# A change to a kernel

A Trainium2 kernel in raw Bass for eight cores. Each change is traced through the code before it is run; then its result is given, and at the end why.

## The inputs

From the reference program:

~~~python
D_MODEL = 1024
BATCH = 8
SEQ = 4096
DEPTH = 4
CHUNK = 64
MEM_TOKENS = 256
N_EVEN = (DEPTH + 1) // 2
N_ODD = DEPTH // 2
HGRN_HEADS = 4
HGRN_DK = 128
HGRN_DV = 128
HGRN_KEY = HGRN_HEADS * HGRN_DK
HGRN_VAL = HGRN_HEADS * HGRN_DV
SSD_HEADS = 8
SSD_HEADDIM = 64
SSD_DINNER = SSD_HEADS * SSD_HEADDIM
SSD_GROUPS = 2
SSD_STATE = 128
SSD_CONV = 4
SSD_CONV_CH = SSD_DINNER + 2 * SSD_GROUPS * SSD_STATE
AB_SPLIT_SIZES = (HGRN_KEY, HGRN_KEY, HGRN_VAL, HGRN_VAL, SSD_DINNER, SSD_CONV_CH, SSD_HEADS)
AB_IN = sum(AB_SPLIT_SIZES)
AB_OUT = HGRN_VAL + SSD_DINNER
CONF_KERNEL = 31
XATTN_HEADS = 4
XATTN_HD = D_MODEL // XATTN_HEADS
D_FF = 4 * D_MODEL
EPS = 1e-6
kernel_name = "hybrid_hgrn2_ssd_conformer_trunk"
def setup_inputs(seed: int = 0) -> dict:
    key = jax.random.key(seed)
    ks = iter(jax.random.split(key, 64))
    f32 = jnp.float32
    def nrm(shape, scale):
        return jax.random.normal(next(ks), shape, f32) * scale
    def gain(shape):
        return 1.0 + 0.02 * jax.random.normal(next(ks), shape, f32)
    D = D_MODEL
    dt0 = jnp.exp(jax.random.uniform(next(ks), (N_EVEN, SSD_HEADS), f32) * (jnp.log(0.1) - jnp.log(0.001)) + jnp.log(0.001))
    return {
        "x": nrm((BATCH, SEQ, D), 1.0),
        "mem": nrm((BATCH, MEM_TOKENS, D), 1.0),
        "mem_norm_w": gain((D,)),
        "norm_mix_w": gain((DEPTH, D)),
        "ab_w_in": nrm((N_EVEN, D, AB_IN), D ** -0.5),
        "hgrn_lb_logits": nrm((N_EVEN, HGRN_KEY), 0.5),
        "hgrn_out_norm_w": gain((N_EVEN, HGRN_VAL)),
        "ssd_conv_w": nrm((N_EVEN, SSD_CONV, SSD_CONV_CH), SSD_CONV ** -0.5),
        "ssd_conv_b": nrm((N_EVEN, SSD_CONV_CH), 0.02),
        "ssd_dt_bias": dt0 + jnp.log(-jnp.expm1(-dt0)),
        "ssd_a_log": jnp.log(jax.random.uniform(next(ks), (N_EVEN, SSD_HEADS), f32, 1.0, 16.0)),
        "ssd_d": gain((N_EVEN, SSD_HEADS)),
        "ssd_norm_w": gain((N_EVEN, SSD_DINNER)),
        "ab_w_out": nrm((N_EVEN, AB_OUT, D), AB_OUT ** -0.5),
        "cv_w_pw1": nrm((N_ODD, D, 2 * D), D ** -0.5),
        "cv_b_pw1": nrm((N_ODD, 2 * D), 0.02),
        "cv_w_dw": nrm((N_ODD, CONF_KERNEL, D), CONF_KERNEL ** -0.5),
        "cv_b_dw": nrm((N_ODD, D), 0.02),
        "cv_ln_w": gain((N_ODD, D)),
        "cv_ln_b": nrm((N_ODD, D), 0.02),
        "cv_w_pw2": nrm((N_ODD, D, D), D ** -0.5),
        "cv_b_pw2": nrm((N_ODD, D), 0.02),
        "norm_xattn_w": gain((DEPTH, D)),
        "xattn_wq": nrm((DEPTH, D, D), D ** -0.5),
        "xattn_wk": nrm((DEPTH, D, D), D ** -0.5),
        "xattn_wv": nrm((DEPTH, D, D), D ** -0.5),
        "xattn_wo": nrm((DEPTH, D, D), D ** -0.5),
        "norm_mlp_w": gain((DEPTH, D)),
        "mlp_w1": nrm((DEPTH, D, D_FF), D ** -0.5),
        "mlp_w2": nrm((DEPTH, D_FF, D), D_FF ** -0.5),
        "final_norm_w": gain((D,)),
    }
~~~

## The kernel

This version passes the check below. Parts that the changes do not touch are left out, as marked.

~~~python
import numpy as np
import concourse.bass as bass
import concourse.mybir as mybir
from concourse.bass_utils import run_bass_kernel_spmd
F32 = mybir.dt.float32
BF16 = mybir.dt.bfloat16
ALU = mybir.AluOpType
AF = mybir.ActivationFunctionType
ENGS = ("pe", "act", "dve", "pool", "sp")
D = 1024
T = 4096
TB = 512
NST = T // TB
KC = 8
MEM = 256
DFF = 4096
EPS = 1e-6
AB_IN = 3592
class Op:
    __slots__ = ("eng", "idx", "fn", "deps", "dma_waits", "signal", "val", "dma_sem")
    def __init__(self, eng, idx, fn):
        self.eng = eng
        self.idx = idx
        self.fn = fn
        self.deps = {}
        self.dma_waits = {}
        self.signal = False
        self.val = 0
        self.dma_sem = None
class Prog:
    def __init__(self, nc):
        self.nc = nc
        self.ops = {e: [] for e in ENGS}
        self.seen = {e: {} for e in ENGS}
        self.seen_dma = {e: {} for e in ENGS}
        self.lastw = {}
        self.readers = {}
        self.dma_sems = {}
        self.dma_last = {}
        self.esem = {}
        self.inherit = {}
        self.bufkeys = {}
        self.read_hook = None
        self.pending = []
        self.out_tokens = []
        self.do_schedule = True
        self.gseq = 0
        self.gseq_c = {}
        self.gseq_d = {}
        self.opclk = {}
        self.dmaclk = {}
        self.dma_prev = {}
    @staticmethod
    def _bufname(k):
        return k[0] if isinstance(k, tuple) else k
    def _record(self, op, tok, reads, writes):
        eng = op.eng
        cc = {}
        cd = {}
        def add(t):
            if t is None:
                return
            if t[0] == "c":
                _, se, si = t
                if se == eng and se == "pe":
                    return
                if cc.get(se, -1) < si:
                    cc[se] = si
            else:
                _, sn, val = t
                if cd.get(sn, 0) < val:
                    cd[sn] = val
# ... lines 73 to 89 left out
        for _, kind, a, b in cands:
# ... lines 91 to 125 left out
    DEF_W = {"pe": 256, "act": 384, "dve": 384, "pool": 512, "sp": 0}
    def op(self, eng, fn, reads=(), writes=(), w=None):
        self.pending.append(("c", eng, None, fn, tuple(reads), tuple(writes), w, False))
        if self.read_hook is not None:
            self.read_hook(reads)
    def dma(self, eng, semname, fn, reads=(), writes=(), w=None, is_out=False):
        self.pending.append(("d", eng, semname, fn, tuple(reads), tuple(writes), w, is_out))
    class _Fake:
        def __init__(self):
            self.call = None
        def __getattr__(self, name):
            def f(*a, **k):
                self.call = (name, a, k)
                return self
            return f
    @staticmethod
    def _fsize(ap):
        n = 1
        for d in ap.shape[1:]:
            n *= d
        return n
    ACT_CLS = None
    def _probe(self, fn, want_cls=False):
        fk = Prog._Fake()
        try:
# ... lines 151 to 179 left out
        kind, eng, _, fn, _, _, w, _ = rec
# ... lines 181 to 197 left out
        self.pending = []
# ... lines 199 to 213 left out
    def _schedule(self, recs):
# ... lines 215 to 219 left out
        for i, r in enumerate(recs):
# ... lines 221 to 230 left out
            for k in r[4]:
                readers.setdefault(k, []).append(i)
            for k in r[5]:
                lastw[k] = i
                readers[k] = []
            preds[i].discard(i)
        lastsem = {}
        for i, r in enumerate(recs):
            if r[0] == "d":
                j = lastsem.get(r[2])
                if j is not None:
                    preds[i].add(j)
                lastsem[r[2]] = i
        succs = [[] for _ in range(n)]
        indeg = [0] * n
        for i in range(n):
            indeg[i] = len(preds[i])
            for j in preds[i]:
                succs[j].append(i)
        durs = [self._dur(r) for r in recs]
        acls = [self._probe(r[3], want_cls=True) if r[1] == "act" and r[0] == "c" else None for r in recs]
        cur_cls = [None]
        blevel = [0.0] * n
# ... lines 254 to 267 left out
        LAT = 0.35
# ... lines 269 to 311 left out
        return order
    def _op_now(self, eng, fn, reads=(), writes=()):
        o = Op(eng, len(self.ops[eng]), fn)
        self.ops[eng].append(o)
        tok = ("c", eng, o.idx)
        self._record(o, tok, reads, writes)
        return tok
    def _dma_now(self, eng, semname, fn, reads=(), writes=()):
        if semname not in self.dma_sems:
            self.dma_sems[semname] = [self.nc.alloc_semaphore("d_" + semname), 0]
        ent = self.dma_sems[semname]
        o = Op(eng, len(self.ops[eng]), fn)
        o.dma_sem = ent[0]
        self.ops[eng].append(o)
        self.dma_prev[semname] = ent[1]
        ent[1] += 16
        tok = ("d", semname, ent[1])
        self._record(o, tok, reads, writes)
        return tok
    def collect(self, bufname):
        assert not self.pending
        best = {}
        for k in self.bufkeys.get(bufname, ()):
            toks = list(self.readers.get(k, {}).values())
            if k in self.lastw:
                toks.append(self.lastw[k])
# ... lines 338 to 346 left out
    def final_wait(self, eng, toks):
        self.flush()
        o = Op(eng, len(self.ops[eng]), None)
        self.ops[eng].append(o)
        for t in toks:
            if t[0] == "c":
                if o.deps.get(t[1], -1) < t[2]:
                    o.deps[t[1]] = t[2]
                    self.ops[t[1]][t[2]].signal = True
            else:
                if o.dma_waits.get(t[1], 0) < t[2]:
                    o.dma_waits[t[1]] = t[2]
    def emit(self):
        nc = self.nc
        for e in ENGS:
            if self.ops[e]:
                self.esem[e] = nc.alloc_semaphore("e_" + e)
# ... lines 364 to 372 left out
        with nc.Block() as block:
            for e in ENGS:
                if not self.ops[e]:
                    continue
                def body(eng, e=e):
                    for o in self.ops[e]:
                        waits = [(self.esem[se], self.ops[se][si].val) for se, si in o.deps.items()]
                        waits += [(self.dma_sems[sn][0], val) for sn, val in o.dma_waits.items()]
                        self.n_wait[e] += len(waits)
                        if o.fn is None:
                            for sem, val in waits:
                                eng.wait_ge(sem, val)
                            continue
                        for sem, val in waits[:-1]:
                            eng.wait_ge(sem, val)
                        ins = o.fn(eng)
                        if waits:
                            ins._wait_ge(*waits[-1])
                        if o.dma_sem is not None:
                            ins.then_inc(o.dma_sem, 16)
                        elif o.signal:
                            ins.then_inc(self.esem[e], 1)
                getattr(block, engobj[e])(body)
class Arena:
    def __init__(self, nc, P, base, size):
        self.nc, self.P = nc, P
        self.base, self.size = base, size
        self.top = 0
        self.live = []
        self.freed = []
        self.uid = 0
    def alloc(self, name, shape, dtype):
        self.P.flush()
        self.uid += 1
        nm = f"{name}_{self.uid}"
        esz = 4 if dtype == F32 else 2
        n = 1
        for s in shape[1:]:
            n *= s
        nbytes = (n * esz + 63) // 64 * 64
        off = self.top
        assert off + nbytes <= self.size, f"SBUF arena overflow allocating {name}: {off + nbytes} > {self.size}"
        self.top += nbytes
        self.peak_top = max(getattr(self, "peak_top", 0), self.top)
        h = self.nc.alloc_sbuf_tensor_at(nm, list(shape), dtype, offset=self.base + off)
        toks = []
        for (fo, fn_, ft) in self.freed:
            if fo < off + nbytes and off < fo + fn_:
                toks.extend(ft)
        if toks:
            self.P.inherit[nm] = toks
        self.live.append((nm, off, nbytes))
        return nm, h.ap()
    def mark(self):
        return (self.top, len(self.live))
    def release(self, mark):
        self.P.flush()
        top, nlive = mark
        for (nm, off, nbytes) in self.live[nlive:]:
# ... lines 432 to 435 left out
        if len(self.freed) > 64:
# ... lines 437 to 444 left out
            self.freed = [(lo, hi - lo, list(allt.values()))]
def _cols(v):
    v = np.asarray(v, np.float32)
    return np.ascontiguousarray(v.reshape(-1, 128).T)
def _rep(v):
    v = np.asarray(v, np.float32).reshape(1, -1)
    return np.ascontiguousarray(np.repeat(v, 128, axis=0))
def pack_consts(inp):
    cols = []
    big = []
    off = {}
    cur = [0]
    def add(name, arr):
        off[name] = (cur[0], arr.shape[1])
        cols.append(arr)
        cur[0] += arr.shape[1]
# ... lines 461 to 466 left out
    for e in range(2):
        add(f"lbl{e}", _cols(inp["hgrn_lb_logits"][e]))
        add(f"onw{e}", _cols(inp["hgrn_out_norm_w"][e]))
        cw = np.asarray(inp["ssd_conv_w"][e], np.float32)
        add(f"scw{e}", np.concatenate([_cols(cw[j]) for j in range(4)], axis=1))
        add(f"scb{e}", _cols(inp["ssd_conv_b"][e]))
        add(f"dtb{e}", _rep(inp["ssd_dt_bias"][e]))
        add(f"alog{e}", _rep(inp["ssd_a_log"][e]))
        big.append((f"dsk{e}", _rep(np.repeat(np.asarray(inp["ssd_d"][e], np.float32), 64))))
        big.append((f"snw{e}", _rep(inp["ssd_norm_w"][e])))
    for o in range(2):
        add(f"bpw1{o}", _cols(inp["cv_b_pw1"][o]))
        wd = np.asarray(inp["cv_w_dw"][o], np.float32)
        add(f"wdw{o}", np.concatenate([_cols(wd[j]) for j in range(31)], axis=1))
        add(f"bdw{o}", _cols(inp["cv_b_dw"][o]))
        add(f"lnw{o}", _cols(inp["cv_ln_w"][o]))
        add(f"lnb{o}", _cols(inp["cv_ln_b"][o]))
        add(f"bpw2{o}", _cols(inp["cv_b_pw2"][o]))
    off["_nsmall"] = (cur[0], 0)
    for name, arr in big:
        add(name, arr)
    return np.ascontiguousarray(np.concatenate(cols, axis=1)), off
def struct_consts():
    p = np.arange(128)[:, None]
    j = np.arange(128)[None, :]
    ident = (p == j).astype(np.float32)
    tri = (p <= j).astype(np.float32)
    scanmask = np.ones((128, 512), np.float32)
    scanmask[:, ::64] = 0.0
    ones = np.ones((128, 128), np.float32)
    arr = np.concatenate([ident, tri, scanmask, ones], axis=1)
    off = {"ident": (0, 128), "tri": (128, 128), "scanmask": (256, 512), "ones": (768, 128)}
    return np.ascontiguousarray(arr), off
WEIGHT_NAMES = ["ab_w_in", "ab_w_out", "cv_w_pw1", "cv_w_pw2", "xattn_wq", "xattn_wk", "xattn_wv",
                "xattn_wo", "mlp_w1", "mlp_w2"]
WEIGHT_SHAPES = {"ab_w_in": [2, 1024, 3592], "ab_w_out": [2, 1024, 1024], "cv_w_pw1": [2, 1024, 2048],
# ... lines 503 to 505 left out
class Builder:
    def __init__(self, nc, coff, soff, ncc, nsc):
        self.nc = nc
        self.P = Prog(nc)
        P = self.P
        self.coff, self.soff = coff, soff
        self.xT = nc.dram_tensor("xT", [D, T], F32, kind="ExternalInput").ap()
        self.memT = nc.dram_tensor("memT", [D, MEM], F32, kind="ExternalInput").ap()
        self.cst_d = nc.dram_tensor("consts", [128, ncc], F32, kind="ExternalInput").ap()
        self.sct_d = nc.dram_tensor("sconsts", [128, nsc], F32, kind="ExternalInput").ap()
        self.W = {n: nc.dram_tensor(n, WEIGHT_SHAPES[n], F32, kind="ExternalInput").ap() for n in WEIGHT_NAMES}
        self.yT = nc.dram_tensor("yT", [D, T], F32, kind="ExternalOutput").ap()
        self.scr = [nc.dram_tensor(f"scr{i}", [D, T], F32, kind="Internal").ap() for i in range(2)]
        total = nc.sbuf_bytes_remaining
        nsm = coff["_nsmall"][0]
        self.cst = nc.alloc_sbuf_tensor("cst", [128, nsm], F32).ap()
        self.sct = nc.alloc_sbuf_tensor("sct", [128, nsc], F32).ap()
        self.ones_bf = nc.alloc_sbuf_tensor("ones_bf", [128, 128], BF16).ap()
        self.ident_bf = nc.alloc_sbuf_tensor("ident_bf", [128, 128], BF16).ap()
        self.mask64 = nc.alloc_sbuf_tensor("mask64", [64, 64], F32).ap()
        self.dv = nc.alloc_sbuf_tensor("derived", [128, 64], F32).ap()
        probe = nc.alloc_sbuf_tensor("arena_probe", [128, 16], F32)
        self.arena_base = nc.lookup_mloc(probe).addr + 64
        self.A = Arena(nc, P, self.arena_base, nc.SBUF_PARTITION_SIZE_BYTES - self.arena_base)
        self.banks = [nc.alloc_psum_tensor(f"ps{i}", [128, 512], F32).ap() for i in range(8)]
        self.bank_i = 0
        self.bfhalf = 0
        self.busy = {}
        self.g_i = 0
        self.gbf_i = 0
        P.read_hook = self._on_reads
        self.wsem = 0
        P.dma("sp", "cst", lambda e: e.dma_start(out=self.cst, in_=self.cst_d[:, 0:nsm]), writes=["cst"])
        P.dma("sp", "sct", lambda e: e.dma_start(out=self.sct, in_=self.sct_d), writes=["sct"])
        so = soff
        P.op("dve", lambda e: e.tensor_copy(out=self.ones_bf, in_=self.S("ones")), reads=["sct"], writes=["ones_bf"])
        P.op("dve", lambda e: e.tensor_copy(out=self.ident_bf, in_=self.S("ident")), reads=["sct"], writes=["ident_bf"])
        P.op("dve", lambda e: e.tensor_copy(out=self.mask64, in_=self.sct[0:64, so["tri"][0]:so["tri"][0] + 64]),
             reads=["sct"], writes=["mask64"])
    def C(self, name, lo=0, n=None):
        o, w = self.coff[name]
        if n is None:
            n = w - lo
        return self.cst[:, o + lo:o + lo + n]
    def S(self, name):
        o, w = self.soff[name]
        return self.sct[:, o:o + w]
    def bank(self):
        i = self.bank_i
        self.bank_i = (i + 1) % 5
        return ("ps", i), self.banks[i]
    def _on_reads(self, reads):
        for k in reads:
            if k in self.busy:
                self.busy[k] -= 1
                if self.busy[k] <= 0:
                    del self.busy[k]
    def gbank(self, n_reads=1):
        for d in range(8):
            i = (self.g_i + d) % 8
            if ("ps", i) not in self.busy:
                self.g_i = (i + 1) % 8
                self.busy[("ps", i)] = n_reads
                return ("ps", i), self.banks[i]
        raise RuntimeError("no free PSUM bank")
    def load_w(self, name, wd, kchunks, ncols, colblk=512, c0=0, defer=False):
        nm, w = self.A.alloc(name, [128, kchunks, ncols], BF16)
        src = wd.rearrange("(k p) n -> p k n", p=128)
        nblk = (ncols + colblk - 1) // colblk
        nk = (kchunks + 7) // 8
        def keys(col_lo, col_hi, k=None):
            bl = range(col_lo // colblk, (col_hi - 1) // colblk + 1)
            if k is None:
                return [(nm, b, kk) for b in bl for kk in range(nk)]
            return [(nm, b, k // 8) for b in bl]
        def issue():
            self._issue_w(nm, w, src, kchunks, ncols, colblk, c0, nblk)
        if defer:
            return w, keys, issue
        issue()
        return w, keys
    def _issue_w(self, nm, w, src, kchunks, ncols, colblk, c0, nblk):
        for b in range(nblk):
            lo = b * colblk
            hi = min(ncols, lo + colblk)
            kstep = max(1, min(kchunks, 8))
            for k0 in range(0, kchunks, kstep):
                self.wsem = (self.wsem + 1) % 8
                self.P.dma("pool", f"w{self.wsem}",
                           lambda e, lo=lo, hi=hi, k0=k0, kstep=kstep: e.dma_start(
                               out=w[:, k0:k0 + kstep, lo:hi], in_=src[:, k0:k0 + kstep, c0 + lo:c0 + hi]),
                           writes=[(nm, b, k0 // kstep)])
    def rms_rstd(self, x, xkey, n, sq, sqn, rstd, rstdn, ncols=TB, bankfn=None):
        P = self.P
        kb, ps = self.bank() if bankfn is None else bankfn(1)
        for c in range(n):
            j = c % 2
            P.op("act", lambda e, c=c, j=j: e.activation(out=sq[:, j, 0:ncols], in_=x[:, c, 0:ncols], func=AF.Square),
                 reads=[xkey(c) if callable(xkey) else xkey], writes=[(sqn, j)])
            P.op("pe", lambda e, c=c, j=j: e.matmul(ps[:, 0:ncols], self.ones_bf, sq[:, j, 0:ncols], start=(c == 0), stop=(c == n - 1)),
                 reads=[(sqn, j), "ones_bf"], writes=[kb])
        P.op("act", lambda e: e.activation(out=rstd[:, 0:ncols], in_=ps[:, 0:ncols], func=AF.Ln, scale=1.0 / (n * 128), bias=EPS),
             reads=[kb], writes=[rstdn])
        P.op("act", lambda e: e.activation(out=rstd[:, 0:ncols], in_=rstd[:, 0:ncols], func=AF.Exp, scale=-0.5),
             reads=[rstdn], writes=[rstdn])
    def make_h(self, x, xkey, gain, rstd, rstdn, hT, hTn, ncols=TB):
        for c in range(KC):
            self.P.op("dve", lambda e, c=c: e.scalar_tensor_tensor(
                out=hT[:, c, 0:ncols], in0=x[:, c, 0:ncols], scalar=gain[:, c:c + 1], in1=rstd[:, 0:ncols],
                op0=ALU.mult, op1=ALU.mult), reads=[xkey, rstdn, "cst"], writes=[(hTn, c)])
    def proj(self, ps, kb, w, wkeys, col, hT, hTn, ncols=TB, m=128):
        for k in range(KC):
            self.P.op("pe", lambda e, k=k: e.matmul(ps[0:m, 0:ncols], w[:, k, col:col + m], hT[:, k, 0:ncols],
                                                     start=(k == 0), stop=(k == KC - 1)),
                      reads=wkeys(col, col + m) + [(hTn, k)], writes=[kb])
    def xstore(self, st, c, buf, bufname, sem):
        d = self.dst[c * 128:(c + 1) * 128, st * TB:(st + 1) * TB]
        self.P.dma("sp", sem, lambda e: e.dma_start(out=d, in_=buf), reads=[bufname], writes=[("dr", self.dst_id, st, c)],
                   is_out=(self.dst_id == "y"))
    def begin_stage(self, src, src_id, dst, dst_id):
        self.src, self.src_id, self.dst, self.dst_id = src, src_id, dst, dst_id
        self.mark = self.A.mark()
    def end_stage(self):
        self.peak = getattr(self, "peak", {})
        self.A.release(self.mark)
    def xload_keys(self, st):
        return [("dr", self.src_id, st, c) for c in range(KC)]
    def stage_mlp(self, l, src, src_id, dst, dst_id):
        P, A = self.P, self.A
# ... lines 635 to 637 left out
        xn, xin = A.alloc("xin", [128, KC, TB], F32)
        hn, hT = A.alloc("hT", [128, KC, TB], BF16)
        hidn, hid = A.alloc("hid", [128, 32, TB], BF16)
        sqn, sq = A.alloc("sq", [128, 2, TB], BF16)
        rn, rstd = A.alloc("rstd", [128, TB], F32)
# ... lines 643 to 647 left out
        def ld(st):
            P.dma("sp", "xin0", lambda e, st=st: e.dma_start(out=xin, in_=srcv[:, :, st * TB:(st + 1) * TB]),
                  reads=self.xload_keys(st), writes=[xn])
        ld(0)
        for st in range(NST):
# ... lines 653 to 679 left out
    def stage_final(self, src, src_id, dst, dst_id):
        P, A = self.P, self.A
        self.begin_stage(src, src_id, dst, dst_id)
        xn, xin = A.alloc("xin", [128, 2, KC, TB], F32)
        sqn, sq = A.alloc("sq", [128, 2, TB], BF16)
        rn, rstd = A.alloc("rstd", [128, TB], F32)
        gain = self.C("g_fin")
        srcv = src.rearrange("(c p) t -> p c t", p=128)
        for st in range(NST):
# ... lines 689 to 698 left out
    def stage_xattn(self, l, src, src_id, dst, dst_id):
        P, A = self.P, self.A
# ... lines 701 to 705 left out
        sqn, sq = A.alloc("sq", [128, 2, TB], BF16)
        rn, rstd = A.alloc("rstd", [128, TB], F32)
# ... lines 708 to 715 left out
        self.rms_rstd(mem, mn_, KC, sq, sqn, rstd, rn, ncols=MEM)
# ... lines 717 to 732 left out
        xn, xin = A.alloc("xin", [128, 2, KC, TB], F32)
        hT2 = [A.alloc(f"hT{i}", [128, KC, TB], BF16) for i in range(2)]
# ... lines 735 to 744 left out
        def ld(st):
            b = st % 2
            P.dma("sp", f"xin{b}", lambda e: e.dma_start(out=xin[:, b], in_=srcv[:, :, st * TB:(st + 1) * TB]),
                  reads=self.xload_keys(st), writes=[(xn, b)])
        ld(0)
        for st in range(NST):
# ... lines 751 to 789 left out
            for o in range(KC):
# ... lines 791 to 794 left out
                P.op("dve", lambda e, ps=ps, j=j, o=o, xb=xb: e.tensor_tensor(out=xr[:, j, :], in0=ps, in1=xb[:, o, :], op=ALU.add),
                     reads=[kb, (xn, b)], writes=[(xrn, j)])
                self.xstore(st, o, xr[:, j, :], (xrn, j), f"xrs{j}")
        self.end_stage()
    def stage_conf(self, l, src, src_id, dst, dst_id):
        P, A = self.P, self.A
        o_ = l // 2
        self.begin_stage(src, src_id, dst, dst_id)
        w1, k1 = self.load_w("pw1", self.W["cv_w_pw1"][o_], 8, 2 * D)
        w2, k2 = self.load_w("pw2", self.W["cv_w_pw2"][o_], 8, D)
        NPE = 18
        dgn, dg = A.alloc("diag", [128, NPE * KC, 128], BF16)
        wdw = self.C(f"wdw{o_}")
        for i in range(NPE * KC):
            if i % 2 == 0:
                P.op("dve", lambda e, i=i: e.tensor_scalar(out=dg[:, i, :], in0=self.S("ident"), scalar1=wdw[:, i:i + 1], scalar2=None,
                                                           op0=ALU.mult), reads=["sct", "cst"], writes=[(dgn, i)])
            else:
                P.op("act", lambda e, i=i: e.activation(out=dg[:, i, :], in_=self.S("ident"), func=AF.Copy, scale=wdw[:, i:i + 1]),
                     reads=["sct", "cst"], writes=[(dgn, i)])
        xn, xin = A.alloc("xin", [128, 2, KC, TB], F32)
        hT2 = [A.alloc(f"hT{i}", [128, KC, TB], BF16) for i in range(2)]
        sqn, sq = A.alloc("sq", [128, 2, TB], BF16)
        rn, rstd = A.alloc("rstd", [128, TB], F32)
        ub2 = [A.alloc(f"ubuf{i}", [128, KC, 30 + TB], BF16) for i in range(2)]
        sgn, sg = A.alloc("sig", [128, 2, TB], BF16)
        vbn, vb = A.alloc("vbuf", [128, KC, TB], F32)
        can, cacc = A.alloc("cacc", [128, 4, TB], F32)
        mnn, mean = A.alloc("mean", [128, TB], F32)
        r2n, rs2 = A.alloc("rs2", [128, TB], F32)
        sT2 = [A.alloc("sT", [128, KC, TB], BF16)] * 2
        xrn, xr = A.alloc("xr", [128, 2, TB], F32)
        gain = self.C(f"g_mix{l}")
        bpw1 = self.C(f"bpw1{o_}")
        bdw = self.C(f"bdw{o_}")
        lnw = self.C(f"lnw{o_}")
        lnb = self.C(f"lnb{o_}")
        bpw2 = self.C(f"bpw2{o_}")
        srcv = src.rearrange("(c p) t -> p c t", p=128)
        for c in range(KC):
            P.op("pool", lambda e, c=c: e.memset(ub2[0][1][:, c, 0:30], 0.0), writes=[(ub2[0][0], c)])
        xri = 0
        def ld(st):
            b = st % 2
            P.dma("sp", f"xin{b}", lambda e: e.dma_start(out=xin[:, b], in_=srcv[:, :, st * TB:(st + 1) * TB]),
                  reads=self.xload_keys(st), writes=[(xn, b)])
        ld(0)
        for st in range(NST):
            b = st % 2
            if st + 1 < NST:
                ld(st + 1)
            xb = xin[:, b]
            (hn, hT), (un, ub), (sTn, sT) = hT2[b], ub2[b], sT2[b]
            (unp, ubp) = ub2[1 - b]
            self.rms_rstd(xb, (xn, b), KC, sq, sqn, rstd, rn)
            self.make_h(xb, (xn, b), gain, rstd, rn, hT, hn)
            for c in range(KC):
                kg, psg = self.bank()
                self.proj(psg, kg, w1, k1, D + c * 128, hT, hn)
                j = c % 2
                P.op("act", lambda e, c=c, j=j, psg=psg: e.activation(out=sg[:, j, :], in_=psg, func=AF.Sigmoid,
                                                                      bias=bpw1[:, KC + c:KC + c + 1]),
                     reads=[kg, "cst"], writes=[(sgn, j)])
                ka, psa = self.bank()
                self.proj(psa, ka, w1, k1, c * 128, hT, hn)
                if st > 0:
                    P.op("pool", lambda e, c=c, ub=ub, ubp=ubp: e.tensor_copy(out=ub[:, c, 0:30], in_=ubp[:, c, TB:TB + 30]),
                         reads=[(unp, c)], writes=[(un, c)])
                P.op("dve", lambda e, c=c, j=j, psa=psa, ub=ub: e.scalar_tensor_tensor(
                    out=ub[:, c, 30:30 + TB], in0=psa, scalar=bpw1[:, c:c + 1], in1=sg[:, j, :], op0=ALU.add, op1=ALU.mult),
                    reads=[ka, (sgn, j), "cst"], writes=[(un, c)])
            for g4 in range(KC // 4):
                cs4 = range(g4 * 4, g4 * 4 + 4)
                pbs = {}
                for c in cs4:
                    kb, ps = self.bank()
                    pbs[c] = (kb, ps)
                    for j in range(NPE):
                        P.op("pe", lambda e, c=c, j=j, ps=ps, ub=ub: e.matmul(ps, dg[:, j * KC + c, :], ub[:, c, j:j + TB],
                                                                      start=(j == 0), stop=(j == NPE - 1)),
                             reads=[(dgn, j * KC + c), (un, c)], writes=[kb])
                for c in cs4:
                    aj = c % 4
                    P.op("dve", lambda e, c=c, aj=aj, ub=ub: e.tensor_scalar(out=cacc[:, aj, :], in0=ub[:, c, NPE:NPE + TB],
                                                                      scalar1=wdw[:, NPE * KC + c:NPE * KC + c + 1], scalar2=None, op0=ALU.mult),
                         reads=[(un, c), "cst"], writes=[(can, aj)])
                for j in range(NPE + 1, 31):
                    for c in cs4:
                        aj = c % 4
                        P.op("dve", lambda e, c=c, j=j, aj=aj, ub=ub: e.scalar_tensor_tensor(out=cacc[:, aj, :], in0=ub[:, c, j:j + TB],
                                                                                      scalar=wdw[:, j * KC + c:j * KC + c + 1], in1=cacc[:, aj, :],
                                                                                      op0=ALU.mult, op1=ALU.add),
                             reads=[(un, c), (can, aj), "cst"], writes=[(can, aj)])
                for c in cs4:
                    aj = c % 4
                    kb, ps = pbs[c]
                    P.op("dve", lambda e, c=c, aj=aj, ps=ps: e.scalar_tensor_tensor(out=vb[:, c, :], in0=ps, scalar=bdw[:, c:c + 1], in1=cacc[:, aj, :],
                                                                                    op0=ALU.add, op1=ALU.add),
                         reads=[kb, (can, aj), "cst"], writes=[(vbn, c)])
            km, psm = self.bank()
            for c in range(KC):
                P.op("pe", lambda e, c=c, psm=psm: e.matmul(psm, self.S("ones"), vb[:, c, :], start=(c == 0), stop=(c == KC - 1)),
                     reads=[(vbn, c), "sct"], writes=[km])
            P.op("act", lambda e, psm=psm: e.activation(out=mean, in_=psm, func=AF.Copy, scale=1.0 / D), reads=[km], writes=[mnn])
            for c in range(KC):
                P.op("dve", lambda e, c=c: e.tensor_tensor(out=vb[:, c, :], in0=vb[:, c, :], in1=mean, op=ALU.subtract),
                     reads=[(vbn, c), mnn], writes=[(vbn, c)])
            self.rms_rstd(vb, lambda c: (vbn, c), KC, sq, sqn, rs2, r2n)
            for c in range(KC):
                P.op("dve", lambda e, c=c: e.tensor_tensor(out=vb[:, c, :], in0=vb[:, c, :], in1=rs2, op=ALU.mult),
                     reads=[(vbn, c), r2n], writes=[(vbn, c)])
                P.op("act", lambda e, c=c, sT=sT: e.activation(out=sT[:, c, :], in_=vb[:, c, :], func=AF.Silu,
                                                        scale=lnw[:, c:c + 1], bias=lnb[:, c:c + 1]),
                     reads=[(vbn, c), "cst"], writes=[(sTn, c)])
            for o in range(KC):
                kb, ps = self.bank()
                self.proj(ps, kb, w2, k2, o * 128, sT, sTn)
                j = xri % 2
                xri += 1
                P.op("dve", lambda e, ps=ps, j=j, o=o, xb=xb: e.scalar_tensor_tensor(
                    out=xr[:, j, :], in0=ps, scalar=bpw2[:, o:o + 1], in1=xb[:, o, :], op0=ALU.add, op1=ALU.add),
                    reads=[kb, (xn, b), "cst"], writes=[(xrn, j)])
                self.xstore(st, o, xr[:, j, :], (xrn, j), f"xrs{j}")
        self.end_stage()
    def stage_mixer(self, l, src, src_id, dst, dst_id):
        P, A = self.P, self.A
# ... lines 921 to 923 left out
        NHC = TBm // 64
        NQ = TBm // 128
# ... lines 926 to 963 left out
        xn, xin = A.alloc("xin", [128, KC, TBm], F32)
        hT2 = [A.alloc(f"hT{i}", [128, KC, TBm], BF16) for i in range(2)]
        sqn, sq = A.alloc("sq", [128, 2, TBm], BF16)
        sqhn, sqh = A.alloc("sqh", [128, 2, TBm], BF16)
        rn, rstd = A.alloc("rstd", [128, TBm], F32)
# ... lines 969 to 971 left out
        TS = []
# ... lines 973 to 1001 left out
        tri = self.S("tri")
        ones_f = self.S("ones")
        scanmask = self.S("scanmask")[:, 0:TBm]
# ... lines 1005 to 1009 left out
        def inter(*gens):
            gens = list(gens)
            while gens:
                for g in list(gens):
                    try:
                        next(g)
                        yield
                    except StopIteration:
                        gens.remove(g)
        def rolling(genfns, width):
            pending = list(genfns)
            active = []
            while pending or active:
                while pending and len(active) < width:
                    active.append(pending.pop(0)())
                for g in list(active):
                    try:
                        next(g)
                        yield
                    except StopIteration:
                        active.remove(g)
        def seq(*gens):
            for g in gens:
                for _ in g:
                    yield
        def ld(st):
            P.dma("sp", "xin0", lambda e, st=st: e.dma_start(out=xin, in_=srcv[:, :, st * TBm:(st + 1) * TBm]),
                  reads=[("dr", src_id, st // 2, c) for c in range(KC)], writes=[xn])
# ... lines 1038 to 1181 left out
        def ssd_chunk(st, q):
# ... lines 1183 to 1186 left out
            S_ = sets[si_]
# ... lines 1188 to 1381 left out
        for st in range(NSTm):
# ... lines 1383 to 1389 left out
def build_program(stages, ncc, nsc, coff, soff):
    nc = bass.Bass("TRN2", target_bir_lowering=False)
    B = Builder(nc, coff, soff, ncc, nsc)
# ... lines 1393 to 1400 left out
        kind = stg[0]
# ... lines 1402 to 1412 left out
    B.P.flush()
    B.P.final_wait("sp", B.P.out_tokens)
    B.P.emit()
    return nc, B
FULL_STAGES = []
# ... lines 1418 to 1439 left out
def kernel(**inputs):
    return run(inputs)
~~~

## The check

Each version is built for the chip and then run in the instruction-level simulator with its race detector on. The run must end, and the outputs must be finite and agree with the reference within bounds. A version can fail by a data race, a semaphore race, a deadlock, NaN or inf, wrong values, a read of memory that it has not written, or a refusal by the build. The simulator fills memory that was never written with NaN and refuses most reads of bytes that still belong to an earlier tile.

## Change 1, to the kernel above

~~~diff
--- before.py
+++ after.py
@@ -16,6 +16,9 @@
 DFF = 4096
 EPS = 1e-6
 AB_IN = 3592
+UH = 30
+UW = UH + T + 2
+RW = TB + 28
 class Op:
     __slots__ = ("eng", "idx", "fn", "deps", "dma_waits", "signal", "val", "dma_sem")
     def __init__(self, eng, idx, fn):
@@ -128,8 +131,8 @@
         self.pending.append(("c", eng, None, fn, tuple(reads), tuple(writes), w, False))
         if self.read_hook is not None:
             self.read_hook(reads)
-    def dma(self, eng, semname, fn, reads=(), writes=(), w=None, is_out=False):
-        self.pending.append(("d", eng, semname, fn, tuple(reads), tuple(writes), w, is_out))
+    def dma(self, eng, semname, fn, reads=(), writes=(), w=None, is_out=False, n=1):
+        self.pending.append(("d", eng, (semname, n), fn, tuple(reads), tuple(writes), w, is_out))
     class _Fake:
         def __init__(self):
             self.call = None
@@ -237,10 +240,10 @@
         lastsem = {}
         for i, r in enumerate(recs):
             if r[0] == "d":
-                j = lastsem.get(r[2])
+                j = lastsem.get(r[2][0])
                 if j is not None:
                     preds[i].add(j)
-                lastsem[r[2]] = i
+                lastsem[r[2][0]] = i
         succs = [[] for _ in range(n)]
         indeg = [0] * n
         for i in range(n):
@@ -317,6 +320,7 @@
         self._record(o, tok, reads, writes)
         return tok
     def _dma_now(self, eng, semname, fn, reads=(), writes=()):
+        semname, count = semname
         if semname not in self.dma_sems:
             self.dma_sems[semname] = [self.nc.alloc_semaphore("d_" + semname), 0]
         ent = self.dma_sems[semname]
@@ -324,7 +328,7 @@
         o.dma_sem = ent[0]
         self.ops[eng].append(o)
         self.dma_prev[semname] = ent[1]
-        ent[1] += 16
+        ent[1] += 16 * count
         tok = ("d", semname, ent[1])
         self._record(o, tok, reads, writes)
         return tok
@@ -386,12 +390,14 @@
                         for sem, val in waits[:-1]:
                             eng.wait_ge(sem, val)
                         ins = o.fn(eng)
+                        group = ins if isinstance(ins, list) else [ins]
                         if waits:
-                            ins._wait_ge(*waits[-1])
+                            group[0]._wait_ge(*waits[-1])
                         if o.dma_sem is not None:
-                            ins.then_inc(o.dma_sem, 16)
+                            for one in group:
+                                one.then_inc(o.dma_sem, 16)
                         elif o.signal:
-                            ins.then_inc(self.esem[e], 1)
+                            group[-1].then_inc(self.esem[e], 1)
                 getattr(block, engobj[e])(body)
 class Arena:
     def __init__(self, nc, P, base, size):
@@ -477,7 +483,9 @@
     for o in range(2):
         add(f"bpw1{o}", _cols(inp["cv_b_pw1"][o]))
         wd = np.asarray(inp["cv_w_dw"][o], np.float32)
-        add(f"wdw{o}", np.concatenate([_cols(wd[j]) for j in range(31)], axis=1))
+        wpad = np.concatenate([wd, np.zeros((1, D), np.float32)], axis=0)
+        wpad = wpad.reshape(8, 4, KC, 4, 32)
+        add(f"wdw{o}", np.ascontiguousarray(wpad.transpose(1, 4, 2, 3, 0)).reshape(128, KC * 32))
         add(f"bdw{o}", _cols(inp["cv_b_dw"][o]))
         add(f"lnw{o}", _cols(inp["cv_ln_w"][o]))
         add(f"lnb{o}", _cols(inp["cv_ln_b"][o]))
@@ -494,8 +502,9 @@
     scanmask = np.ones((128, 512), np.float32)
     scanmask[:, ::64] = 0.0
     ones = np.ones((128, 128), np.float32)
-    arr = np.concatenate([ident, tri, scanmask, ones], axis=1)
-    off = {"ident": (0, 128), "tri": (128, 128), "scanmask": (256, 512), "ones": (768, 128)}
+    id32 = (p % 32 == np.arange(32)[None, :]).astype(np.float32)
+    arr = np.concatenate([ident, tri, scanmask, ones, id32], axis=1)
+    off = {"ident": (0, 128), "tri": (128, 128), "scanmask": (256, 512), "ones": (768, 128), "id32": (896, 32)}
     return np.ascontiguousarray(arr), off
 WEIGHT_NAMES = ["ab_w_in", "ab_w_out", "cv_w_pw1", "cv_w_pw2", "xattn_wq", "xattn_wk", "xattn_wv",
                 "xattn_wo", "mlp_w1", "mlp_w2"]
@@ -515,6 +524,7 @@
         self.sct_d = nc.dram_tensor("sconsts", [128, nsc], F32, kind="ExternalInput").ap()
         self.W = {n: nc.dram_tensor(n, WEIGHT_SHAPES[n], F32, kind="ExternalInput").ap() for n in WEIGHT_NAMES}
         self.yT = nc.dram_tensor("yT", [D, T], F32, kind="ExternalOutput").ap()
+        self.ud = nc.dram_tensor("uconv", [D, UW], BF16, kind="Internal").ap()
         self.scr = [nc.dram_tensor(f"scr{i}", [D, T], F32, kind="Internal").ap() for i in range(2)]
         total = nc.sbuf_bytes_remaining
         nsm = coff["_nsmall"][0]
@@ -802,27 +812,28 @@
         self.begin_stage(src, src_id, dst, dst_id)
         w1, k1 = self.load_w("pw1", self.W["cv_w_pw1"][o_], 8, 2 * D)
         w2, k2 = self.load_w("pw2", self.W["cv_w_pw2"][o_], 8, D)
-        NPE = 18
-        dgn, dg = A.alloc("diag", [128, NPE * KC, 128], BF16)
         wdw = self.C(f"wdw{o_}")
-        for i in range(NPE * KC):
-            if i % 2 == 0:
-                P.op("dve", lambda e, i=i: e.tensor_scalar(out=dg[:, i, :], in0=self.S("ident"), scalar1=wdw[:, i:i + 1], scalar2=None,
-                                                           op0=ALU.mult), reads=["sct", "cst"], writes=[(dgn, i)])
-            else:
-                P.op("act", lambda e, i=i: e.activation(out=dg[:, i, :], in_=self.S("ident"), func=AF.Copy, scale=wdw[:, i:i + 1]),
-                     reads=["sct", "cst"], writes=[(dgn, i)])
+        dgn, dg = A.alloc("taps", [128, KC * 32, 32], BF16)
+        for c in range(KC):
+            P.op("dve", lambda e, c=c: e.tensor_tensor(
+                out=dg[:, c * 32:(c + 1) * 32, :], in0=self.S("id32")[:, None, :].to_broadcast([128, 32, 32]),
+                in1=wdw[:, c * 32:(c + 1) * 32].unsqueeze(2).to_broadcast([128, 32, 32]), op=ALU.mult),
+                reads=["sct", "cst"], writes=[(dgn, c)])
         xn, xin = A.alloc("xin", [128, 2, KC, TB], F32)
         hT2 = [A.alloc(f"hT{i}", [128, KC, TB], BF16) for i in range(2)]
         sqn, sq = A.alloc("sq", [128, 2, TB], BF16)
         rn, rstd = A.alloc("rstd", [128, TB], F32)
-        ub2 = [A.alloc(f"ubuf{i}", [128, KC, 30 + TB], BF16) for i in range(2)]
+        NU = 4
+        un, ub = A.alloc("ubuf", [128, NU, TB], BF16)
+        NR = 4
+        Rn, R = A.alloc("taprows", [128, NR, 4, RW], BF16)
+        zn, zpad = A.alloc("zpad", [128, KC, 32], BF16)
         sgn, sg = A.alloc("sig", [128, 2, TB], BF16)
-        vbn, vb = A.alloc("vbuf", [128, KC, TB], F32)
-        can, cacc = A.alloc("cacc", [128, 4, TB], F32)
+        vb2 = [A.alloc(f"vbuf{i}", [128, KC, TB], F32) for i in range(2)]
+        vsn, vs = A.alloc("vsum", [128, TB], F32)
         mnn, mean = A.alloc("mean", [128, TB], F32)
         r2n, rs2 = A.alloc("rs2", [128, TB], F32)
-        sT2 = [A.alloc("sT", [128, KC, TB], BF16)] * 2
+        sTn, sT = A.alloc("sT", [128, KC, TB], BF16)
         xrn, xr = A.alloc("xr", [128, 2, TB], F32)
         gain = self.C(f"g_mix{l}")
         bpw1 = self.C(f"bpw1{o_}")
@@ -831,21 +842,32 @@
         lnb = self.C(f"lnb{o_}")
         bpw2 = self.C(f"bpw2{o_}")
         srcv = src.rearrange("(c p) t -> p c t", p=128)
-        for c in range(KC):
-            P.op("pool", lambda e, c=c: e.memset(ub2[0][1][:, c, 0:30], 0.0), writes=[(ub2[0][0], c)])
+        udv = self.ud.rearrange("(c p) t -> p c t", p=128)
+        P.op("pool", lambda e: e.memset(zpad, 0.0), writes=[zn])
+        P.dma("sp", "uw0", lambda e: e.dma_start(out=udv[:, :, 0:UH], in_=zpad[:, :, 0:UH]), reads=[zn],
+              writes=[("u", c, -1) for c in range(KC)])
+        P.dma("sp", "uw1", lambda e: e.dma_start(out=udv[:, :, UH + T:UW], in_=zpad[:, :, 0:2]), reads=[zn],
+              writes=[("u", c, NST) for c in range(KC)])
         xri = 0
         def ld(st):
             b = st % 2
             P.dma("sp", f"xin{b}", lambda e: e.dma_start(out=xin[:, b], in_=srcv[:, :, st * TB:(st + 1) * TB]),
                   reads=self.xload_keys(st), writes=[(xn, b)])
+        def tap_rows(c, st):
+            r0 = c * 128
+            t0 = st * TB
+            out = []
+            for s in range(4):
+                out.append(self.ud[r0:r0 + 128, t0 + s:t0 + s + RW].rearrange("(g p) t -> p g t", p=32))
+            return out
         ld(0)
+        gi = 0
         for st in range(NST):
             b = st % 2
             if st + 1 < NST:
                 ld(st + 1)
             xb = xin[:, b]
-            (hn, hT), (un, ub), (sTn, sT) = hT2[b], ub2[b], sT2[b]
-            (unp, ubp) = ub2[1 - b]
+            (hn, hT), (vbn, vb) = hT2[b], vb2[b]
             self.rms_rstd(xb, (xn, b), KC, sq, sqn, rstd, rn)
             self.make_h(xb, (xn, b), gain, rstd, rn, hT, hn)
             for c in range(KC):
@@ -857,54 +879,45 @@
                      reads=[kg, "cst"], writes=[(sgn, j)])
                 ka, psa = self.bank()
                 self.proj(psa, ka, w1, k1, c * 128, hT, hn)
-                if st > 0:
-                    P.op("pool", lambda e, c=c, ub=ub, ubp=ubp: e.tensor_copy(out=ub[:, c, 0:30], in_=ubp[:, c, TB:TB + 30]),
-                         reads=[(unp, c)], writes=[(un, c)])
-                P.op("dve", lambda e, c=c, j=j, psa=psa, ub=ub: e.scalar_tensor_tensor(
-                    out=ub[:, c, 30:30 + TB], in0=psa, scalar=bpw1[:, c:c + 1], in1=sg[:, j, :], op0=ALU.add, op1=ALU.mult),
-                    reads=[ka, (sgn, j), "cst"], writes=[(un, c)])
-            for g4 in range(KC // 4):
-                cs4 = range(g4 * 4, g4 * 4 + 4)
-                pbs = {}
-                for c in cs4:
-                    kb, ps = self.bank()
-                    pbs[c] = (kb, ps)
-                    for j in range(NPE):
-                        P.op("pe", lambda e, c=c, j=j, ps=ps, ub=ub: e.matmul(ps, dg[:, j * KC + c, :], ub[:, c, j:j + TB],
-                                                                      start=(j == 0), stop=(j == NPE - 1)),
-                             reads=[(dgn, j * KC + c), (un, c)], writes=[kb])
-                for c in cs4:
-                    aj = c % 4
-                    P.op("dve", lambda e, c=c, aj=aj, ub=ub: e.tensor_scalar(out=cacc[:, aj, :], in0=ub[:, c, NPE:NPE + TB],
-                                                                      scalar1=wdw[:, NPE * KC + c:NPE * KC + c + 1], scalar2=None, op0=ALU.mult),
-                         reads=[(un, c), "cst"], writes=[(can, aj)])
-                for j in range(NPE + 1, 31):
-                    for c in cs4:
-                        aj = c % 4
-                        P.op("dve", lambda e, c=c, j=j, aj=aj, ub=ub: e.scalar_tensor_tensor(out=cacc[:, aj, :], in0=ub[:, c, j:j + TB],
-                                                                                      scalar=wdw[:, j * KC + c:j * KC + c + 1], in1=cacc[:, aj, :],
-                                                                                      op0=ALU.mult, op1=ALU.add),
-                             reads=[(un, c), (can, aj), "cst"], writes=[(can, aj)])
-                for c in cs4:
-                    aj = c % 4
-                    kb, ps = pbs[c]
-                    P.op("dve", lambda e, c=c, aj=aj, ps=ps: e.scalar_tensor_tensor(out=vb[:, c, :], in0=ps, scalar=bdw[:, c:c + 1], in1=cacc[:, aj, :],
-                                                                                    op0=ALU.add, op1=ALU.add),
-                         reads=[kb, (can, aj), "cst"], writes=[(vbn, c)])
+                ui = gi % NU
+                ri = gi % NR
+                gi += 1
+                P.op("dve", lambda e, c=c, j=j, psa=psa, ui=ui: e.scalar_tensor_tensor(
+                    out=ub[:, ui, :], in0=psa, scalar=bpw1[:, c:c + 1], in1=sg[:, j, :], op0=ALU.add, op1=ALU.mult),
+                    reads=[ka, (sgn, j), "cst"], writes=[(un, ui)])
+                P.dma("sp", f"uw{ui}", lambda e, c=c, ui=ui, st=st: e.dma_start(
+                    out=self.ud[c * 128:(c + 1) * 128, UH + st * TB:UH + (st + 1) * TB], in_=ub[:, ui, :]),
+                    reads=[(un, ui)], writes=[("u", c, st)])
+                P.dma("sp", f"ur{ri}", lambda e, c=c, ri=ri, st=st: [
+                    e.dma_start(out=R[32 * s:32 * (s + 1), ri], in_=v) for s, v in enumerate(tap_rows(c, st))],
+                    reads=[("u", c, st), ("u", c, st - 1)] + ([("u", c, NST)] if st == NST - 1 else []),
+                    writes=[(Rn, ri)], n=4, w=4.0)
+                kb, ps = self.bank()
+                P.op("pe", lambda e, c=c, ri=ri, ps=ps: [
+                    e.matmul(ps[32 * g:32 * (g + 1), :], dg[:, c * 32 + g * 8 + m, :], R[:, ri, g, 4 * m:4 * m + TB],
+                             start=(m == 0), stop=(m == 7)) for m in range(8) for g in range(4)],
+                    reads=[(dgn, c), (Rn, ri)], writes=[kb], w=12 * TB)
+                P.op("act", lambda e, c=c, ps=ps, vb=vb: e.activation(out=vb[:, c, :], in_=ps, func=AF.Identity, bias=bdw[:, c:c + 1]),
+                     reads=[kb, "cst"], writes=[(vbn, c)])
+                if c == 1:
+                    P.op("pool", lambda e, vb=vb: e.tensor_tensor(out=vs, in0=vb[:, 0, :], in1=vb[:, 1, :], op=ALU.add),
+                         reads=[(vbn, 0), (vbn, 1)], writes=[vsn])
+                elif c > 1:
+                    P.op("pool", lambda e, c=c, vb=vb: e.tensor_tensor(out=vs, in0=vs, in1=vb[:, c, :], op=ALU.add),
+                         reads=[vsn, (vbn, c)], writes=[vsn])
             km, psm = self.bank()
-            for c in range(KC):
-                P.op("pe", lambda e, c=c, psm=psm: e.matmul(psm, self.S("ones"), vb[:, c, :], start=(c == 0), stop=(c == KC - 1)),
-                     reads=[(vbn, c), "sct"], writes=[km])
+            P.op("pe", lambda e, psm=psm: e.matmul(psm, self.S("ones"), vs, start=True, stop=True),
+                 reads=[vsn, "sct"], writes=[km])
             P.op("act", lambda e, psm=psm: e.activation(out=mean, in_=psm, func=AF.Copy, scale=1.0 / D), reads=[km], writes=[mnn])
             for c in range(KC):
-                P.op("dve", lambda e, c=c: e.tensor_tensor(out=vb[:, c, :], in0=vb[:, c, :], in1=mean, op=ALU.subtract),
+                P.op("dve", lambda e, c=c, vb=vb: e.tensor_tensor(out=vb[:, c, :], in0=vb[:, c, :], in1=mean, op=ALU.subtract),
                      reads=[(vbn, c), mnn], writes=[(vbn, c)])
-            self.rms_rstd(vb, lambda c: (vbn, c), KC, sq, sqn, rs2, r2n)
+            self.rms_rstd(vb, lambda c, vbn=vbn: (vbn, c), KC, sq, sqn, rs2, r2n)
             for c in range(KC):
-                P.op("dve", lambda e, c=c: e.tensor_tensor(out=vb[:, c, :], in0=vb[:, c, :], in1=rs2, op=ALU.mult),
+                P.op("dve", lambda e, c=c, vb=vb: e.tensor_tensor(out=vb[:, c, :], in0=vb[:, c, :], in1=rs2, op=ALU.mult),
                      reads=[(vbn, c), r2n], writes=[(vbn, c)])
-                P.op("act", lambda e, c=c, sT=sT: e.activation(out=sT[:, c, :], in_=vb[:, c, :], func=AF.Silu,
-                                                        scale=lnw[:, c:c + 1], bias=lnb[:, c:c + 1]),
+                P.op("act", lambda e, c=c, vb=vb: e.activation(out=sT[:, c, :], in_=vb[:, c, :], func=AF.Silu,
+                                                               scale=lnw[:, c:c + 1], bias=lnb[:, c:c + 1]),
                      reads=[(vbn, c), "cst"], writes=[(sTn, c)])
             for o in range(KC):
                 kb, ps = self.bank()
~~~

### Trace

1. Hunks in order.
 - Constants: `UH = 30`, `UW = UH + T + 2` = 4128, `RW = TB + 28` = 540.
 - `Prog.dma` gains `n`. `r[2]` becomes `(semname, n)`, `lastsem` keys on `r[2][0]`, and `_dma_now` unpacks it and adds `16 * count`.
 - `emit` accepts a list of instructions.
 - `pack_consts` re-lays `wdw` as 256 columns. `struct_consts` adds `id32` at 896.
 - New internal DRAM tensor `uconv` [1024, 4128] BF16.
 - `stage_conf`: the diagonals become `taps` [128, 256, 32]. `ub2` becomes a ring of 4, `taprows` holds 4 slots, and `zpad`, a second `vbuf` and `vsum` appear. The DVE taps and `cacc` go. The convolution goes through DRAM, with 32 matmuls into four quadrants of one bank. The mean is taken from `vs`.

2. Does the grouped semaphore count agree? A `ur{ri}` record has `n=4`, so `ent[1]` goes 0, 64, 128. `for one in group: one.then_inc(o.dma_sem, 16)` posts 4 × 16 = 64. The PE waits for the full 64, which no subset of the four can reach. The Trainium skill (DMA: Bandwidth & Descriptors) warns that two DMAs in flight on one semaphore make intermediate values meaningless; here the consumer's value is the sum of all four. Group two on slot 0 (gi = 4) writes `(Rn, 0)`, so its first DMA waits for the conv matmuls of gi = 0, which themselves waited for 64. Counts hold.

3. Does the wait cover all members? `group[0]._wait_ge(*waits[-1])` sits on the first member and the others follow in the same engine's stream. On SP the issuing sequencer blocks at the first. On PE, matmuls start in program order. The signal goes on `group[-1]`, and matmuls complete in order. The weights `dg` are written once at stage start and covered by `(dgn, c)`. This closes.

4. How do `_schedule`, `_probe`, `_dur` and flush handle the tuple and the list? Those lines are partly left out. The printed `_Fake` returns itself, so a list of fakes is harmless, and `_dma_now` unpacks its second argument. No conclusion is drawn from the unseen lines.

5. Weight layout. `wpad` [32, 1024] reshaped (8, 4, KC, 4, 32) is (m, s, c, g, p), with tap = 4m + s. `transpose(1, 4, 2, 3, 0)` gives (s, p, c, g, m): row 32s + p, column c·32 + g·8 + m. `dg[:, c * 32 + g * 8 + m, :]` multiplies that by `id32`, whose row 32s + p has a one at column p. The [128, 32] stationary therefore sums the four shifts for 32 channels. Tap 31 (m = 7, s = 3) has weight exactly 0. `id32` starts at 128 + 128 + 512 + 128 = 896, as declared.

6. Are the four PSUM quadrants safe? Outputs are `ps[32 * g:32 * (g + 1), :]`, M = 32, N = 512 fp32 = one bank. `start=(m == 0)` fires for g = 0..3 in turn. The Trainium skill (PSUM) says that the first-matmul clear covers the bank times only the written quadrants, so four open groups in different quadrants do not disturb each other. Each starts at 0, 32, 64 or 96, a legal column tile. All use K = 128, so no differing row tiles meet in the bank. ACT reads after the last matmul's signal.

7. Space. Removed: 36864 (diag) + 17344 (two ubuf) + 8192 (cacc) = 62400 bytes. Added: 16384 (taps) + 4096 (ubuf) + 17280 (taprows) + 512 (zpad) + 16384 (second vbuf) + 2048 (vsum) = 56704. The stage shrinks.

8. New operands. The `vs` adds are on pool with SBUF operands only, which GpSimd may access. Their successive reads of `vsn` are recorded, since `_record` skips only PE's own dependencies. The `dg` build is a DVE tensor_tensor over SBUF with both inputs starting at partition 0. The final `matmul(psm, ones, vs)` is fp32, as before. The DMA halves are both [32, 4, 540], with partitions in dim 0 on the SBUF side. No illegal operand appears.

9. What does each tap-row DMA read, and who wrote it? The source is `self.ud[r0:r0 + 128, t0 + s:t0 + s + RW]`. The writes are columns 0..29 (zeros), `UH + st * TB:UH + (st + 1) * TB` per block, and 4126..4127 (zeros).
 - First trip, c = 0, st = 0, t0 = 0. Written: 0..29 and 30..541. s = 0 reads 0..539, s = 1 reads 1..540, s = 2 reads 2..541, s = 3 reads 3..542.
 - Column 542 is outside. It belongs to block 1, whose write is columns 542..1053, recorded as `("u", 0, 1)`.

10. Does something order block 1's write before this read? The reads list is `("u", c, st)`, `("u", c, st - 1)`, and `("u", c, NST)` only when `st == NST - 1`. Block 1's record also comes later in the program. The write of (c, 1) needs `proj` of trip 1. Trip 1's first bank follows, in the five-bank rotation, an output bank of trip 0. That output needs `sT`, then `mean`, then `vs`, then every convolution of trip 0. So the read is always before the write: no race arises, but column 542 is certainly unwritten at that time in the first conformer stage.

11. Is the unwritten element consumed? It lands in `R[96:128, ri, g, 539]`. The matmul for m = 7 takes `R[:, ri, g, 28:540]`, so its last column, t = 511, uses index 539. Its weights on rows 96..127 are tap 31, zero. The contraction forms 0 × the unwritten value. DRAM never written holds NaN in the simulator, and 0 × NaN = NaN, so output column 511 is NaN for every channel. ACT copies it with a bias into `vb`, then `vs`, the mean, the norm and `xr` carry it on.

12. Middle and last trips. st = 3: t0 = 1536, s = 3 reads up to 2078, while blocks up to 3 wrote 30..2077. The fault repeats. st = 7: t0 = 3584, the top read is 4126 = UH + T, covered by the `uw1` zeros and the added key. Only the last block is padded. The second conformer stage would find old finite values in these columns.

13. Remaining places. The halo t0..t0+29 comes from block st - 1, which is declared. The `ub` slot reuse at gi + 4 waits for the `uw` DMA that reads it. `zpad` is memset before its two reads. The tap offset ud[t0 + t + tap] equals the old `ub[:, c, j:j + TB]` window, so the arithmetic is otherwise right.

14. Weighing: one fault, certain on every schedule. Each of the first seven blocks of the first conformer stage reads one column of `uconv` not yet written, multiplies it by zero weights and would yield NaN. The cause is a never-written read; its expected appearance is a non-finite value in R or PSUM. The forecast is failure by NaN, with the never-written-read class as the close alternative.

Verdict before the run: it produces NaN or inf (chance of passing: 5 in 100).

### Result

The version produced NaN or inf.

~~~text
NonfiniteError: uconv has 128 nan elements, 0.1851851851851852%
~~~

## Trying a fix

Step 9 found it: the message stops the `uconv` read itself, before step 11's contraction. Its 128 elements are 4 × 32 rows of one unwritten column, 1/540 = 0.185 %. The `s = 3` copy must end one column earlier, and its zero-weight slot needs finite filling.

~~~diff
--- before.py
+++ after.py
@@ -845,4 +845,5 @@
         udv = self.ud.rearrange("(c p) t -> p c t", p=128)
         P.op("pool", lambda e: e.memset(zpad, 0.0), writes=[zn])
+        P.op("pool", lambda e: e.memset(R[:, :, :, RW - 1:RW], 0.0), writes=[(Rn, i) for i in range(NR)])
         P.dma("sp", "uw0", lambda e: e.dma_start(out=udv[:, :, 0:UH], in_=zpad[:, :, 0:UH]), reads=[zn],
               writes=[("u", c, -1) for c in range(KC)])
@@ -859,5 +860,5 @@
             out = []
             for s in range(4):
-                out.append(self.ud[r0:r0 + 128, t0 + s:t0 + s + RW].rearrange("(g p) t -> p g t", p=32))
+                out.append(self.ud[r0:r0 + 128, t0 + s:t0 + s + RW - s // 3].rearrange("(g p) t -> p g t", p=32))
             return out
         ld(0)
@@ -890,5 +891,5 @@
                     reads=[(un, ui)], writes=[("u", c, st)])
                 P.dma("sp", f"ur{ri}", lambda e, c=c, ri=ri, st=st: [
-                    e.dma_start(out=R[32 * s:32 * (s + 1), ri], in_=v) for s, v in enumerate(tap_rows(c, st))],
+                    e.dma_start(out=R[32 * s:32 * (s + 1), ri, :, 0:RW - s // 3], in_=v) for s, v in enumerate(tap_rows(c, st))],
                     reads=[("u", c, st), ("u", c, st - 1)] + ([("u", c, NST)] if st == NST - 1 else []),
                     writes=[(Rn, ri)], n=4, w=4.0)
~~~

The highest column read becomes `t0 + 541`, the last of block `st`, so every source column is written and declared. Index 539 on partitions 96 to 127 stays zero, since no later copy touches it. The memset's four keys order it before each slot's first copy. Counts and space are unchanged. The remaining risk is a fault behind the first read: the quadrant matmuls, grouped semaphores or left-out scheduling lines. Chance of passing: 80 in 100.

The patched version passed the check.

The run confirms that the patched version no longer meets the unwritten column and that no second fault shows; it was not run on a chip. The patch cures the fault: the column is not read, and the spare slot is a written zero. Nothing of the change is given up. The highest read is now 4125, so the `uw1` padding and the `("u", c, NST)` key could go. No hunk was tested alone.

## Why change 1 failed

The rule comes from the check: never-written memory holds NaN, and the run stops at the copy that reads it, whatever weight the value would meet later. A zero weight would not have cancelled the NaN either. Before the change, each tap read `ub[:, c, j:j + TB]` with j at most 30, so index 541 was the last, and the same trip wrote it. There was no tap 31.

On a chip the column holds whatever DRAM held. Finite bytes are cancelled by the zero weight, while NaN or inf bytes would spoil column t = 511. The code writes nothing there before the read in the first conformer stage, so the harm depends on those bytes.

The trace in hindsight. The forecast of the trace was right. Steps 9 and 10 decided it. The recount of step 10 agrees: 35 bank requests per trip, a multiple of five, so trip 1's first bank is that of output o = 3. Step 14 is false in "a non-finite value in R or PSUM": the message names `uconv`, the DMA's source. The NaN path of step 11 through matmul, `vb` and `xr` was not run; its arithmetic fits the code. The space sums of step 7, 62400 and 56704 bytes, hold before the 64-byte rounding in `Arena.alloc`. With it each old `ubuf` takes 8704 bytes, which makes the first sum 62464 and leaves the second unchanged, so the stage still shrinks. Step 4 drew nothing from left-out lines. The first result left steps 2, 3 and 6 unproved; the patched version keeps the grouped semaphore count and the four quadrants and passes the check.

To carry over. When a windowed load replaces per-tap slices and a tap is padded with zero weight, compare the first and last column of every shifted window with what has been written before the read, by that trip, an earlier one or a padding copy. A zero weight neither makes an unwritten read legal nor cancels a NaN.
